# A change to a kernel

A Trainium2 kernel in Tile. Each change is traced through the code before it is run; then its result is given, and at the end why.

## The inputs

From the reference program:

~~~python
D_MODEL = 1024
BATCH = 1
SEQ = 256
DEPTH = 2
DN_HEADS = 8
DN_DK = 128
DN_DV = 128
DN_CONV = 4
DN_CHUNK = 64
SB_HEADS = 8
SB_DH = 64
SB_BLOCK = 128
D_FF = 3584
N_EXPERTS = 8
TOP_K = 2
MOE_BLOCK = 128
EPS = 1e-6
N_DENSE = (DEPTH + 1) // 2
N_MOE = DEPTH // 2
N_BRANCH = 2
DN_QK = DN_HEADS * DN_DK
DN_V = DN_HEADS * DN_DV
SB_W = SB_HEADS * SB_DH
_WIDTHS = (2 * DN_QK + DN_V, DN_V, DN_HEADS, DN_HEADS, SB_W, SB_W, SB_W, N_BRANCH * D_MODEL)
IN_COLS = sum(_WIDTHS)
SPLIT_AT = tuple(int(s) for s in np.cumsum(_WIDTHS)[:-1])
kernel_name = "hybrid_deltanet_stickbreaking_moe_adaln"
_drawn_inputs = setup_inputs
def setup_inputs(seed: int = 0) -> dict:
    key = jax.random.key(seed)
    ks = jax.random.split(key, 26)
    f32 = jnp.float32
    def nrm(k, shape, scale):
        return jax.random.normal(k, shape, f32) * scale
    L = DEPTH
    dt = jnp.exp(jax.random.uniform(ks[9], (L, DN_HEADS), f32, math.log(1e-3), math.log(1e-1)))
    return {
        "x": nrm(ks[0], (BATCH, SEQ, D_MODEL), 1.0),
        "c": nrm(ks[1], (BATCH, D_MODEL), 1.0),
        "ada_w": nrm(ks[2], (L, D_MODEL, 6 * D_MODEL), 0.5 * D_MODEL ** -0.5),
        "ada_b": nrm(ks[3], (L, 6 * D_MODEL), 0.02),
        "norm_mix": 1.0 + nrm(ks[4], (L, D_MODEL), 0.05),
        "norm_ffn": 1.0 + nrm(ks[5], (L, D_MODEL), 0.05),
        "w_in": nrm(ks[6], (L, D_MODEL, IN_COLS), D_MODEL ** -0.5),
        "conv_w": nrm(ks[7], (L, DN_CONV, 2 * DN_QK + DN_V), DN_CONV ** -0.5),
        "dn_a_log": jnp.log(jax.random.uniform(ks[8], (L, DN_HEADS), f32, 1.0, 16.0)),
        "dn_dt_bias": dt + jnp.log(-jnp.expm1(-dt)),
        "dn_out_norm": 1.0 + nrm(ks[10], (L, DN_DV), 0.05),
        "w_up_dn": nrm(ks[11], (L, DN_V, D_MODEL), DN_V ** -0.5),
        "w_up_sb": nrm(ks[12], (L, SB_W, D_MODEL), SB_W ** -0.5),
        "w_out": nrm(ks[13], (L, D_MODEL, D_MODEL), D_MODEL ** -0.5),
        "ffn_w1": nrm(ks[14], (N_DENSE, D_MODEL, D_FF), D_MODEL ** -0.5),
        "ffn_w3": nrm(ks[15], (N_DENSE, D_MODEL, D_FF), D_MODEL ** -0.5),
        "ffn_w2": nrm(ks[16], (N_DENSE, D_FF, D_MODEL), D_FF ** -0.5),
        "router_w": nrm(ks[17], (N_MOE, D_MODEL, N_EXPERTS), D_MODEL ** -0.5),
        "router_b": nrm(ks[18], (N_MOE, N_EXPERTS), 0.01),
        "moe_w1": nrm(ks[19], (N_MOE, N_EXPERTS, D_MODEL, D_FF), D_MODEL ** -0.5),
        "moe_w3": nrm(ks[20], (N_MOE, N_EXPERTS, D_MODEL, D_FF), D_MODEL ** -0.5),
        "moe_w2": nrm(ks[21], (N_MOE, N_EXPERTS, D_FF, D_MODEL), D_FF ** -0.5),
        "final_norm": 1.0 + nrm(ks[22], (D_MODEL,), 0.05),
    }
def setup_inputs(seed=0):
    import zlib
    import numpy as np
    out = dict(_drawn_inputs(seed))
    spreads = {}
    factors = {'norm_mix': 2.989, 'dn_out_norm': 5.083, 'router_b': 32.734, 'norm_ffn': 4.529}
    for name, (base, spread) in spreads.items():
        noise = np.random.default_rng([zlib.crc32(name.encode()), seed]).standard_normal(out[name].shape)
        drawn = base * np.exp(spread * noise) if base else spread * noise
        out[name] = __import__('jax').numpy.asarray(drawn.astype(out[name].dtype))
    for name, factor in factors.items():
        out[name] = (out[name] * factor).astype(out[name].dtype)
    return out
~~~

## The kernel

This version passes the check below. Parts that the changes do not touch are left out, as marked.

~~~python
from collections import deque
from contextlib import ExitStack, contextmanager
from itertools import chain
import numpy as np
import concourse.bass as bass
import concourse.tile as tile
from concourse import mybir
from concourse._compat import with_exitstack
F32 = mybir.dt.float32
F32R = mybir.dt.float32r
BF16 = mybir.dt.bfloat16
I32 = mybir.dt.int32
U32 = mybir.dt.uint32
AF = mybir.ActivationFunctionType
ALU = mybir.AluOpType
AX = mybir.AxisListType
P = 128
S = 256
D = 1024
KC = D // P
H = 8
HP = H // 2
CH = 64
NCH = S // CH
DEPTH = 2
DFF = 3584
NE = 8
SBH = 8
SBD = 64
EPS = 1e-6
NEG = -1e30
C_K, C_V, C_Z, C_BA, C_SQ, C_SK, C_SV, C_GD, C_GS = 1024, 2048, 3072, 4096, 4112, 4624, 5136, 5648, 6672
CST = {}
def constants():
    cols, at = [], 0
    def put(name, a):
        nonlocal at
        CST[name] = (at, at + a.shape[1])
        at += a.shape[1]
        cols.append(a.astype(np.float32))
# ... lines 41 to 54 left out
    tri = np.where(p < j, 0.0, NEG)
    put("mask", np.concatenate([tri, np.zeros((P, P)), tri], axis=1))
    return np.ascontiguousarray(np.concatenate(cols, axis=1))
_CST = constants()
@with_exitstack
def trunk_kernel(
    ctx: ExitStack,
    tc: tile.TileContext,
    x_in, c_in, ada_w, ada_b, norm_mix, norm_ffn, w_in, conv_w, dn_a_log, dn_dt_bias, dn_out_norm,
    w_up_dn, w_up_sb, w_out, ffn_w1, ffn_w3, ffn_w2, router_w, router_b, moe_w1, moe_w3, moe_w2,
    final_norm, cst_in, out, tap=lambda name, ap: None, stop=None,
):
    nc = tc.nc
    V, A, G, T = nc.vector, nc.scalar, nc.gpsimd, nc.tensor
    pc = ctx.enter_context(tc.tile_pool(name="pc", bufs=1))
    pw = ctx.enter_context(tc.tile_pool(name="pw", bufs=1))
    fixed = dict(raw=3, sm=28)
    phase_m = dict(hi=3, lo=3, r8=4, r4=2, f8=6, f4=6, t2=6, i2=5, s2=4, t2r=1)
    banks_m = dict(g=2, s=2, a=3, v=1)
    phase_f = dict(raw2=3, hi=6, lo=6, r8=2, f4=4, t2=4, t2r=4)
    phase_b = dict(raw2=2, hi=5, lo=5, r8=4, f8=1, f4=4, t2=5, t2r=4, xn=2, pe=4, pte=2)
    pools = dict(raw=pw, sm=pc)
    bufs = dict(fixed)
    uid = [0]
    def mk(tag, shape, dt=F32):
        uid[0] += 1
        import sys
        fr=sys._getframe(1)
        while fr.f_code.co_name in ('bank','sm'): fr=fr.f_back
        return pools[tag].tile(shape, dt, tag=tag, name=f"{tag}_{fr.f_code.co_name}{fr.f_lineno}_{uid[0]}", bufs=bufs[tag])
    @contextmanager
    def phase(name, tags, banks):
        with (
            tc.tile_pool(name=name, bufs=1) as pool,
            tc.tile_pool(name=name + "p", bufs=1, space=bass.MemoryType.PSUM) as pp,
        ):
            for t, n in tags.items():
                pools[t], bufs[t] = pool, n
            for t, n in banks.items():
                pools[t], bufs[t] = pp, n
            yield
        for t in tags:
            del pools[t]
    def bank(tag):
        return mk(tag, [P, 512])
    def sm(shape, dt=F32):
        n = int(np.prod(shape[1:]))
        t = mk("sm", [P, 16], dt)
        r = t[:, :n]
        if len(shape) == 3:
            r = r.rearrange("p (a b) -> p a b", b=shape[2])
        return r
    kept = CST["kept"][1]
    cst = pc.tile([P, kept], F32, tag="cst", name="cst")
    nc.scalar.dma_start(cst, cst_in[:, 0:kept])
    C = {k: cst[:, a:b] for k, (a, b) in CST.items() if b <= kept}
    ident = C["ident"]
    ones = pc.tile([P, P], F32, tag="ones", name="ones")
    G.memset(ones, 1.0)
    identb = pc.tile([P, P], BF16, tag="identb", name="identb")
    maskb = pc.tile([P, 3 * P], BF16, tag="maskb", name="maskb")
    A.copy(identb, ident)
    x = pc.tile([P, 2, D], F32, tag="x", name="x")
    nc.scalar.dma_start(x, x_in[0].rearrange("(b p) d -> p b d", p=P))
    cols = [pc.tile([P, 80], F32, tag=f"cols{l}", name=f"cols{l}") for l in range(DEPTH)]
    convc = [pc.tile([P, 4, 24], F32, tag=f"conv{l}", name=f"conv{l}") for l in range(DEPTH)]
    csil = pc.tile([P, KC], F32, tag="csil", name="csil")
    hrow = pc.tile([P, 2, 2 * H], F32, tag="hrow", name="hrow")
    def setup():
        mask = mk("t2", [P, 512])[:, : 3 * P]
        nc.scalar.dma_start(mask, cst_in[:, kept : kept + 3 * P])
        A.copy(maskb, mask)
        for l in range(DEPTH):
            rows = mk("t2", [P, 512])[:, :P]
            G.memset(rows, 0.0)
            nc.scalar.dma_start(rows[0:48, :], ada_b[l].rearrange("(r p) -> r p", p=P))
            nc.scalar.dma_start(rows[48:56, :], norm_mix[l].rearrange("(r p) -> r p", p=P))
            nc.scalar.dma_start(rows[56:64, :], norm_ffn[l].rearrange("(r p) -> r p", p=P))
            nc.scalar.dma_start(rows[64:65, :], dn_out_norm[l : l + 1, :])
            if l == 0:
                nc.scalar.dma_start(rows[65:73, :], c_in[0].rearrange("(r p) -> r p", p=P))
            rows2 = mk("t2", [P, 512])[:, :P]
            G.memset(rows2, 0.0)
            nc.scalar.dma_start(rows2[0:96, :], conv_w[l].rearrange("j (r p) -> (j r) p", p=P))
            ps = bank("a")
            T.transpose(ps[:, 0:P], rows, ident)
            T.transpose(ps[:, P : 2 * P], rows2, ident)
            V.tensor_copy(cols[l], ps[:, 0:80])
            V.tensor_copy(convc[l], ps[:, P : P + 96].rearrange("p (j r) -> p j r", r=24))
        A.activation(csil, cols[0][:, 65:73], AF.Silu)
        for l in range(DEPTH):
            nc.scalar.dma_start(hrow[:, l, 0:H], dn_dt_bias[l : l + 1, :].partition_broadcast(P))
            nc.scalar.dma_start(hrow[:, l, H : 2 * H], dn_a_log[l : l + 1, :].partition_broadcast(P))
    modc = [pc.tile([P, 48], F32, tag=f"mod{l}", name=f"mod{l}") for l in range(DEPTH)]
    def ada_unit(l, m, acc, q):
        raw = mk("raw", [P, 2048])
        rv = raw.rearrange("p (k n) -> p k n", n=D)
        nc.sync.dma_start(
            rv, ada_w[l, 256 * q : 256 * q + 256, m * D : (m + 1) * D].rearrange("(k p) n -> p k n", p=P)
        )
        for k in range(2):
            s = csil[:, 2 * q + k : 2 * q + k + 1]
            if q == 0 and k == 0:
                V.tensor_scalar(acc, rv[:, k, :], s, None, ALU.mult)
            else:
                V.scalar_tensor_tensor(acc, rv[:, k, :], s, acc, ALU.mult, ALU.add)
    def ada_end(l, m, acc):
        ps = bank("a")
        for j in range(KC):
            T.matmul(ps[:, j : j + 1], acc[:, j * P : (j + 1) * P], ones[:, 0:1], start=True, stop=True)
        V.tensor_add(modc[l][:, m * KC : (m + 1) * KC], ps[:, 0:KC], cols[l][:, m * KC : (m + 1) * KC])
    ada_todo = []
    def ada_queue(l, mods):
        for m in mods:
            acc = []
            for q in range(4):
                def unit(l=l, m=m, q=q, acc=acc):
                    if q == 0:
                        acc.append(mk("f4", [P, D]))
                    ada_unit(l, m, acc[0], q)
                    if q == 3:
                        ada_end(l, m, acc[0])
                ada_todo.append(unit)
    def ada_tick(n=1):
        for _ in range(n):
            if ada_todo:
                ada_todo.pop(0)()
    awc = [pc.tile([P, 2, KC], F32, tag=f"aw{l}", name=f"aw{l}") for l in range(DEPTH)]
    def rsqrt(v, shape):
        n = int(np.prod(shape[1:]))
        y, a, b = sm([P, n]), sm([P, n]), sm([P, n])
        V.tensor_scalar(y.bitcast(I32), v.bitcast(I32), -0.5, 1597463007.0, ALU.mult, ALU.add)
        for _ in range(3):
            V.tensor_mul(a, y, y)
            V.scalar_tensor_tensor(b, a, -0.5, v, ALU.mult, ALU.mult)
            V.scalar_tensor_tensor(y, b, 1.5, y, ALU.add, ALU.mult)
        return y
    turn = [0]
    def load(src, kc, n):
        turn[0] += 1
        raw = mk("raw2" if "raw2" in pools and turn[0] % 2 else "raw", [P, 2048])
        rv = raw[:, : kc * n].rearrange("p (k n) -> p k n", n=n)
        nc.sync.dma_start(rv, src)
        return rv
    def split(part, kc, n):
        hi = mk("hi", [P, 1024], F32R)
        lo = mk("lo", [P, 1024], F32R)
        hv = hi[:, : kc * n].rearrange("p (k n) -> p k n", n=n)
        lv = lo[:, : kc * n].rearrange("p (k n) -> p k n", n=n)
        A.copy(hv, part)
        V.tensor_sub(lv, part, hv.bitcast(F32))
        return hv, lv
    pieces = deque()
    def fill(n):
        for _ in range(n):
            while pieces and next(pieces[0], pieces) is pieces:
                pieces.popleft()
    def drain(gens):
        for g in gens:
            for _ in g:
                pass
    def until(g):
        while g in pieces:
            fill(1)
    def gemm_t(src, kc, n, act, each):
        xh, xl = act
        rv = load(src.rearrange("(k p) n -> p k n", p=P), kc, n)
        for b0 in range(n // 256):
            ps = bank("g")
            pv = ps.rearrange("p (b t) -> p b t", t=S)
            for b in range(2):
                cb = 2 * b0 + b
                hv, lv = split(rv[:, :, cb * P : (cb + 1) * P], kc, P)
                for k in range(kc):
                    T.matmul(pv[:, b, :], hv[:, k, :], xh[:, k, :], start=(k == 0), stop=False)
                    T.matmul(pv[:, b, :], hv[:, k, :], xl[:, k, :], start=False, stop=False)
                for k in range(kc):
                    T.matmul(pv[:, b, :], lv[:, k, :], xh[:, k, :], start=False, stop=(k == kc - 1))
                if b == 0:
                    yield
            each(b0, pv)
            yield
    def gemm_n(src, act, each):
        xh, xl = act
        rv = load(src.rearrange("(k p) n -> p k n", p=P), KC, 256)
        parts = [split(rv[:, 4 * q : 4 * q + 4, :], 4, 256) for q in range(2)]
        ps = bank("g")
        pv = ps.rearrange("p (b t) -> p b t", t=256)
        for b in range(2):
            w = slice(b * P, (b + 1) * P)
            for q, (hv, lv) in enumerate(parts):
                for i in range(4):
                    k = 4 * q + i
                    T.matmul(pv[:, b, :], xh[:, k, w], hv[:, i, :], start=(k == 0), stop=False)
                    T.matmul(pv[:, b, :], xl[:, k, w], hv[:, i, :], start=False, stop=False)
                for i in range(4):
                    k = 4 * q + i
                    T.matmul(pv[:, b, :], xh[:, k, w], lv[:, i, :], start=False, stop=(k == KC - 1))
            if b == 0:
                yield
        each(pv)
        yield
    def xnorm():
        ss = sm([P, 2])
        for b in range(2):
            junk = mk("f4", [P, D])
            A.activation(junk, x[:, b, :], AF.Square, accum_out=ss[:, b : b + 1])
        v = sm([P, 2])
        V.tensor_scalar(v, ss, 1.0 / D, EPS, ALU.mult, ALU.add)
        return rsqrt(v, [P, 2])
    def normed(l, first):
        m_sh, m_sc = (0, 1) if first else (3, 4)
        w0 = 48 if first else 56
        aw = awc[l][:, 0 if first else 1]
        V.scalar_tensor_tensor(
            aw, modc[l][:, m_sc * KC : (m_sc + 1) * KC], 1.0, cols[l][:, w0 : w0 + KC], ALU.add, ALU.mult
        )
        r = xnorm()
        hh = mk("r8", [P, KC, S], F32R)
        hl = mk("r8", [P, KC, S], F32R)
        xn = []
        for b in range(2):
            t = mk("f4", [P, D])
            V.tensor_scalar(t, x[:, b, :], r[:, b : b + 1], None, ALU.mult)
            xn.append(t)
        for g in range(KC // 2):
            ps = bank("a")
            pv = ps.rearrange("p (k t) -> p k t", t=S)
            for k in range(2):
                for b in range(2):
                    kc = 2 * g + k
                    T.transpose(pv[:, k, b * P : (b + 1) * P], xn[b][:, kc * P : (kc + 1) * P], ident)
            h32 = mk("t2", [P, 512]).rearrange("p (k t) -> p k t", t=S)
            for k in range(2):
                kc = 2 * g + k
                V.tensor_scalar(
                    h32[:, k, :], pv[:, k, :], aw[:, kc : kc + 1],
                    modc[l][:, m_sh * KC + kc : m_sh * KC + kc + 1], ALU.mult, ALU.add,
                )
            A.copy(hh[:, 2 * g : 2 * g + 2, :], h32)
            V.tensor_sub(hl[:, 2 * g : 2 * g + 2, :], h32, hh[:, 2 * g : 2 * g + 2, :].bitcast(F32))
        return (hh, hl), xn
    def gate_rows(l, m):
        gt = mk("f4", [P, D])
        for j in range(2):
            ps = bank("a")
            for i in range(4):
                kc = 4 * j + i
                dg = mk("t2", [P, 512])[:, :P]
                V.tensor_scalar(dg, ident, modc[l][:, m * KC + kc : m * KC + kc + 1], None, ALU.mult)
                T.matmul(ps[:, i * P : (i + 1) * P], ones, dg, start=True, stop=True)
            A.copy(gt[:, j * 512 : (j + 1) * 512], ps)
        return gt
    def mixer(l, act):
        wl = w_in[l]
        hh, hl = act
        bav = mk("t2", [P, 512])[:, : KC * 16].rearrange("p (k n) -> p k n", n=16)
        nc.scalar.dma_start(bav, wl[:, C_BA : C_BA + 16].rearrange("(k p) n -> p k n", p=P))
        bh, bl = (t.rearrange("p (k n) -> p k n", n=16) for t in mk("t2r", [P, 2, KC * 16], F32R).unbind(1)) \
            if False else [
                t[:, i].rearrange("p (k n) -> p k n", n=16)
                for t in [mk("t2r", [P, 2, KC * 16], F32R)] for i in range(2)
            ]
        A.copy(bh, bav)
        V.tensor_sub(bl, bav, bh.bitcast(F32))
        ps = bank("a")
        pba = ps[:, 0:32].rearrange("p (b n) -> p b n", n=16)
        for b in range(2):
            w = slice(b * P, (b + 1) * P)
            for k in range(KC):
                T.matmul(pba[:, b, :], hh[:, k, w], bh[:, k, :], start=(k == 0), stop=False)
                T.matmul(pba[:, b, :], hh[:, k, w], bl[:, k, :], start=False, stop=False)
                T.matmul(pba[:, b, :], hl[:, k, w], bh[:, k, :], start=False, stop=(k == KC - 1))
        bg = pc.tile([P, 2, 16], F32, tag="bg", name=f"bg{l}")
        e0, e1, e2 = sm([P, 2, H]), sm([P, 2, H]), sm([P, 2, H])
        A.activation(e0, pba[:, :, 0:H], AF.Exp, scale=-1.0)
        V.tensor_scalar(e0, e0, 1.0, None, ALU.add)
        V.reciprocal(bg[:, :, 0:H], e0)
        nega = sm([P, H])
        A.activation(nega, hrow[:, l, H : 2 * H], AF.Exp)
        V.tensor_tensor(e1, pba[:, :, H : 2 * H], hrow[:, l, 0:H].unsqueeze(1).broadcast_to([P, 2, H]), ALU.add)
        A.activation(e2, e1, AF.Abs)
        A.activation(e2, e2, AF.Exp, scale=-1.0)
        A.activation(e2, e2, AF.Ln, bias=1.0)
        V.scalar_tensor_tensor(e1, e1, 0.0, e2, ALU.max, ALU.add)
        V.scalar_tensor_tensor(
            bg[:, :, H : 2 * H], e1, -1.0, nega.unsqueeze(1).broadcast_to([P, 2, H]), ALU.mult, ALU.mult
        )
        hs = pc.tile([P, 6, HP, NCH], F32, tag="hs", name=f"hs{l}")
        pks = [bank("a")[:, 0:24].rearrange("p (k q n) -> p k q n", n=2, q=HP) for _ in range(2)]
        for n in range(NCH):
            pk = pks[n % 2]
            r = slice((n % 2) * CH, (n % 2) * CH + CH)
            for hp in range(2):
                o = slice(hp * CH, hp * CH + CH)
                bsl = bg[r, n // 2, hp : H : 2]
                gsl = bg[r, n // 2, H + hp : 2 * H : 2]
# ... lines 352 to 356 left out
        beta, gc, gl = hs[:, 0], hs[:, 1], hs[:, 2]
# ... lines 358 to 385 left out
        elast = pc.tile([P, NCH, H], F32, tag="elast", name=f"elast{l}")
# ... lines 387 to 389 left out
        A.activation(df, df, AF.Exp, scale=-1.0)
# ... lines 391 to 421 left out
        def natural(ct):
            ps = bank("v")
            pn = ps.rearrange("p (n d) -> p n d", d=P)
            for n in range(NCH):
                T.transpose(pn[:, n, :], ct[:, n].rearrange("p h c -> p (h c)"), ident)
            return pn
# ... lines 428 to 446 left out
        def on_q(p, pv):
            ct = qT[:, p]
            conv(pv, 2 * p, ct)
            rq = inv_norm(ct)
            V.tensor_scalar(rqs[:, p], rq, float(P**-0.5), None, ALU.mult)
        def on_v(p, pv):
            ct = mk("t2", [P, NCH, 2, CH])
            conv(pv, 16 + 2 * p, ct)
            pn = natural(ct)
            V.tensor_tensor(vb[:, p], pn, beta[:, p].unsqueeze(2).broadcast_to([P, NCH, P]), ALU.mult)
# ... lines 457 to 459 left out
        def proj(base, u, each):
            yield from gemm_t(wl[:, base + 256 * u : base + 256 * u + 256], KC, 256, act, lambda _, pv: each(u, pv))
        def z_unit(u):
            yield from proj(C_Z, u, lambda u, pv: A.activation(zs[:, 2 * u : 2 * u + 2, :], pv, AF.Silu))
            ada_tick()
# ... lines 465 to 471 left out
        def sk_unit(u):
            yield from proj(C_SK, u, lambda u, pv: A.copy(late["sqk"][:, 4 + 2 * u : 6 + 2 * u, :], pv))
        def sv_unit(u):
            yield from gemm_n(wl[:, C_SV + 256 * u : C_SV + 256 * u + 256], act,
                              lambda pv: A.copy(sv[:, :, 256 * u : 256 * u + 256], pv))
# ... lines 477 to 482 left out
        qk = mk("f4", [P, HP * NCH, CH])
        def inner(f, src, dec, dst):
            pv = bank("a").rearrange("p (i e) -> p i e", e=CH)
            for i in range(8):
# ... lines 487 to 586 left out
        def up_sb_unit(u):
            def each(b0, pv):
                ms = late["ms"][:, 4 * u + 2 * b0 : 4 * u + 2 * b0 + 2, :]
                V.scalar_tensor_tensor(ms, ms, 1.0, pv, ALU.add, ALU.mult)
            yield from gemm_t(w_up_sb[l][:, 512 * u : 512 * u + 512], 4, 512, (oh, ol), each)
            ada_tick()
# ... lines 593 to 604 left out
        for _ in range(6):
# ... lines 606 to 608 left out
        for _ in range(12):
# ... lines 610 to 683 left out
        for u in range(4):
            def on_dn(_, pv, u=u):
                w = slice(2 * u, 2 * u + 2)
                V.scalar_tensor_tensor(gd[:, w, :], gd[:, w, :], 1.0, pv, ALU.add, ALU.mult)
                V.tensor_add(ms[:, w, :], ms[:, w, :], gd[:, w, :])
                A.activation(mh[:, w, :], ms[:, w, :], AF.Copy, scale=0.5)
                V.scalar_tensor_tensor(
                    ml[:, w, :], ms[:, w, :], 0.5, mh[:, w, :].bitcast(F32), ALU.mult, ALU.subtract
                )
            drain([gemm_t(w_up_dn[l][:, 256 * u : 256 * u + 256], KC, 256, (th, tl), on_dn)])
            ada_tick()
        tap(f"mh{l}", mh.bitcast(F32))
        gt = gate_rows(l, 2)
        for u in range(4):
            def on_out(pv, u=u):
                w = slice(256 * u, 256 * u + 256)
                t = mk("t2", [P, 2, 256])
                V.tensor_tensor(t, pv, gt[:, w].unsqueeze(1).broadcast_to([P, 2, 256]), ALU.mult)
                V.tensor_add(x[:, :, w], x[:, :, w], t)
            drain([gemm_n(w_out[l][:, 256 * u : 256 * u + 256], (mh, ml), on_out)])
            ada_tick()
        tap(f"xm{l}", x)
    def ffn(l, j, act):
        acc = [[bank("a") for _ in range(2)] for _ in range(2)]
        NF = DFF // 256
        for f in range(NF):
            w = slice(256 * f, 256 * f + 256)
            sl = mk("t2", [P, 2, S])
            drain([gemm_t(ffn_w1[j][:, w], KC, 256, act, lambda _, pv: A.activation(sl, pv, AF.Silu))])
            gh = mk("t2r", [P, 512], F32R).rearrange("p (k t) -> p k t", t=S)
            gl = mk("t2r", [P, 512], F32R).rearrange("p (k t) -> p k t", t=S)
            def on3(_, pv):
                V.tensor_mul(sl, sl, pv)
                A.copy(gh, sl)
                V.tensor_sub(gl, sl, gh.bitcast(F32))
            drain([gemm_t(ffn_w3[j][:, w], KC, 256, act, on3)])
            rv = load(ffn_w2[j][w, :].rearrange("(k p) n -> p k n", p=P), 2, D)
            for k in range(2):
                hv, lv = split(rv[:, k : k + 1, :], 1, D)
                for b in range(2):
                    tw = slice(b * P, (b + 1) * P)
                    for nb in range(2):
                        nw = slice(512 * nb, 512 * nb + 512)
                        first, last = f == 0 and k == 0, f == NF - 1 and k == 1
                        T.matmul(acc[b][nb], gh[:, k, tw], hv[:, 0, nw], start=first, stop=False)
                        T.matmul(acc[b][nb], gh[:, k, tw], lv[:, 0, nw], start=False, stop=False)
                        T.matmul(acc[b][nb], gl[:, k, tw], hv[:, 0, nw], start=False, stop=last)
            ada_tick(2)
        gt = gate_rows(l, 5)
        for b in range(2):
            for nb in range(2):
                nw = slice(512 * nb, 512 * nb + 512)
                t = mk("t2", [P, 512])
                V.tensor_mul(t, acc[b][nb], gt[:, nw])
                V.tensor_add(x[:, b, nw], x[:, b, nw], t)
        tap(f"xf{l}", x)
    def route(j, act):
        hh, hl = act
        raw = mk("t2", [P, 512])
        rw = raw[:, : KC * NE].rearrange("p (k n) -> p k n", n=NE)
        nc.scalar.dma_start(rw, router_w[j].rearrange("(k p) n -> p k n", p=P))
        rb = pc.tile([P, NE], F32, tag="rb", name="rb")
        nc.scalar.dma_start(rb, router_b[j : j + 1, :].partition_broadcast(P))
        rh = mk("t2r", [P, 512], F32R)[:, : KC * NE].rearrange("p (k n) -> p k n", n=NE)
        rl = mk("t2r", [P, 512], F32R)[:, : KC * NE].rearrange("p (k n) -> p k n", n=NE)
        A.copy(rh, rw)
        V.tensor_sub(rl, rw, rh.bitcast(F32))
        ps = bank("a")
        pg = ps[:, 0 : 2 * NE].rearrange("p (b n) -> p b n", n=NE)
        for b in range(2):
            w = slice(b * P, (b + 1) * P)
            for k in range(KC):
                T.matmul(pg[:, b, :], hh[:, k, w], rh[:, k, :], start=(k == 0), stop=False)
                T.matmul(pg[:, b, :], hh[:, k, w], rl[:, k, :], start=False, stop=False)
                T.matmul(pg[:, b, :], hl[:, k, w], rh[:, k, :], start=False, stop=(k == KC - 1))
        rt = pc.tile([P, 6, 2, NE], F32, tag="rt", name="rt")
        lg, oa, wt, pos, tmp = (rt[:, i] for i in range(5))
        V.tensor_tensor(lg, pg, rb.unsqueeze(1).broadcast_to([P, 2, NE]), ALU.add)
        m8, i8 = sm([P, 2, NE]), sm([P, 2, NE], U32)
        for b in range(2):
            V.max(m8[:, b, :], lg[:, b, :])
            V.max_index(i8[:, b, :], m8[:, b, :], lg[:, b, :])
        top = sm([P, 2, 2])
        V.tensor_copy(top, i8[:, :, 0:2])
        wgt = sm([P, 2, 2])
        V.tensor_sub(wgt, m8[:, :, 0:2], m8[:, :, 0:1].broadcast_to([P, 2, 2]))
        A.activation(wgt, wgt, AF.Exp)
        den = sm([P, 2])
        V.tensor_reduce(den, wgt, AX.X, ALU.add)
        V.reciprocal(den, den)
        V.tensor_tensor(wgt, wgt, den.unsqueeze(2).broadcast_to([P, 2, 2]), ALU.mult)
        io = C["iota"][:, 0:NE]
        for b in range(2):
            V.tensor_scalar(oa[:, b, :], io, top[:, b, 0:1], None, ALU.is_equal)
            V.tensor_scalar(tmp[:, b, :], io, top[:, b, 1:2], None, ALU.is_equal)
            V.tensor_scalar(wt[:, b, :], oa[:, b, :], wgt[:, b, 0:1], None, ALU.mult)
            V.scalar_tensor_tensor(wt[:, b, :], tmp[:, b, :], wgt[:, b, 1:2], wt[:, b, :], ALU.mult, ALU.add)
        V.tensor_add(oa, oa, tmp)
        ps = bank("a")
        T.matmul(ps[:, 0:NE], C["before"], oa[:, 0, :], start=True, stop=True)
        T.matmul(ps[:, NE : 2 * NE], C["before"], oa[:, 1, :], start=True, stop=False)
        T.matmul(ps[:, NE : 2 * NE], ones, oa[:, 0, :], start=False, stop=True)
        V.tensor_copy(pos, ps[:, 0 : 2 * NE].rearrange("p (b n) -> p b n", n=NE))
        ps = bank("a")
        T.matmul(ps[:, 0:NE], ones, oa[:, 0, :], start=True, stop=False)
        T.matmul(ps[:, 0:NE], ones, oa[:, 1, :], start=False, stop=True)
        most = pc.tile([P, 1], F32, tag="most", name="most")
        mosti = pc.tile([P, 1], I32, tag="mosti", name="mosti")
        V.tensor_reduce(most, ps[:, 0:NE], AX.X, ALU.max)
        V.tensor_copy(mosti, most)
        return oa, wt, pos, mosti
    def experts(l, j, xnh, xnl, oa, wt, pos, fm, fresh):
        pes = {}
        def gather(e0):
# ... lines 798 to 807 left out
            for g in range(KC // 2):
                ps = bank("a")
                pv = ps.rearrange("p (k t) -> p k t", t=2 * P)
                for k in range(2):
                    kc = 2 * g + k
                    n = 0
                    for b in range(2):
                        for src in (xnh, xnl):
                            T.matmul(
                                pv[:, k, :], src[:, b, kc * P : (kc + 1) * P],
                                pe[:, b].rearrange("p e s -> p (e s)"),
                                start=(n == 0), stop=(n == 3),
                            )
                            n += 1
                h32 = mk("t2", [P, 512]).rearrange("p (k t) -> p k t", t=2 * P)
                for k in range(2):
                    kc = 2 * g + k
                    V.tensor_scalar(
                        h32[:, k, :], pv[:, k, :], awc[l][:, 1, kc : kc + 1],
                        modc[l][:, 3 * KC + kc : 3 * KC + kc + 1], ALU.mult, ALU.add,
                    )
                A.copy(gh[:, 2 * g : 2 * g + 2, :], h32)
                V.tensor_sub(gl[:, 2 * g : 2 * g + 2, :], h32, gh[:, 2 * g : 2 * g + 2, :].bitcast(F32))
            return gh, gl
        def halves(src, kc, n):
            rv = load(src.rearrange("(k p) n -> p k n", p=P), kc, n)
            for i in range(2):
                yield split(rv[:, i * kc // 2 : (i + 1) * kc // 2, :], kc // 2, n)
        def up(wsrc, xh, xl):
            ps = bank("g")
            for u in range(2):
                for i, (hv, lv) in enumerate(halves(wsrc[512 * u : 512 * u + 512, :], 4, 512)):
                    k0 = 4 * u + 2 * i
                    for k in range(2):
# ... lines 842 to 846 left out
        NF = DFF // 512
# ... lines 848 to 873 left out
        def turned(s1):
# ... lines 875 to 881 left out
            return gh, gl
        def down(e, f, gh, gl):
            ye = st[e][2]
            for u in range(2):
                r0 = 512 * f + 256 * u
                for i, (hv, lv) in enumerate(halves(moe_w2[j, e][r0 : r0 + 256, :], 2, D)):
                    kk = 2 * u + i
                    gs = slice(kk * P, (kk + 1) * P)
                    first, last = f == 0 and kk == 0, f == NF - 1 and kk == 3
                    for nb in range(2):
                        nw = slice(512 * nb, 512 * nb + 512)
                        T.matmul(ye[nb], gh[:, gs], hv[:, 0, nw], start=first, stop=False)
                        T.matmul(ye[nb], gl[:, gs], hv[:, 0, nw], start=False, stop=False)
                    for nb in range(2):
                        nw = slice(512 * nb, 512 * nb + 512)
                        T.matmul(ye[nb], gh[:, gs], lv[:, 0, nw], start=False, stop=last)
        def finish(e):
            pte, ws, ye = st.pop(e)
            yh = mk("f4", [P, D], F32R)
            yl = mk("f4", [P, D], F32R)
            for nb in range(2):
                nw = slice(512 * nb, 512 * nb + 512)
                A.activation(yh[:, nw], ye[nb], AF.Copy, scale=ws)
                V.scalar_tensor_tensor(yl[:, nw], ye[nb], ws, yh[:, nw].bitcast(F32), ALU.mult, ALU.subtract)
            for b in range(2):
                for nb in range(2):
                    nw = slice(512 * nb, 512 * nb + 512)
                    ps = bank("a")
                    T.matmul(ps, pte[:, b * P : (b + 1) * P], yh[:, nw], start=True, stop=False)
                    T.matmul(ps, pte[:, b * P : (b + 1) * P], yl[:, nw], start=False, stop=True)
                    if fresh and e == 0:
                        A.copy(fm[:, b, nw], ps)
                    else:
                        V.tensor_add(fm[:, b, nw], fm[:, b, nw], ps)
        gath = {0: gather(0)}
        late = None
        for e in range(NE):
            begin(e)
            for f in range(NF):
# ... lines 921 to 929 left out
                late = (e, f, s1)
                if e % 2 == 1 and f == 3 and e < NE - 1:
                    gath[(e + 1) // 2] = gather(e + 1)
        g = turned(late[2])
        down(late[0], late[1], *g)
        finish(late[0])
    def moe(l, j):
        act, xn = normed(l, False)
        xnh = mk("xn", [P, 2, D], F32R)
        xnl = mk("xn", [P, 2, D], F32R)
        for b in range(2):
            A.copy(xnh[:, b, :], xn[b])
            V.tensor_sub(xnl[:, b, :], xn[b], xnh[:, b, :].bitcast(F32))
        oa, wt, pos, most = route(j, act)
        fm = mk("f8", [P, 2, D])
        experts(l, j, xnh, xnl, oa, wt, pos, fm, True)
        many = nc.values_load(most[0:1, 0:1], min_val=0, max_val=S)
        with tc.If(many > P):
            V.tensor_scalar(pos, pos, float(-P), None, ALU.add)
            experts(l, j, xnh, xnl, oa, wt, pos, fm, False)
        gt = gate_rows(l, 5)
        for b in range(2):
            t = mk("f4", [P, D])
            V.tensor_mul(t, fm[:, b, :], gt)
            V.tensor_add(x[:, b, :], x[:, b, :], t)
    with phase("m0", phase_m, banks_m):
        setup()
        ada_queue(0, [0, 1])
        ada_tick(99)
        ada_queue(0, [2, 3, 4, 5])
        act, _ = normed(0, True)
        tap("h0", act[0].bitcast(F32))
        mixer(0, act)
        ada_tick(99)
    with phase("f0", phase_f, dict(g=3, a=5)):
        ada_queue(1, range(6))
        ffn(0, 0, normed(0, False)[0])
        ada_tick(99)
    if stop == "l0":
        nc.sync.dma_start(out[0].rearrange("(b p) d -> p b d", p=P), x)
        return
    with phase("m1", phase_m, banks_m):
        mixer(1, normed(1, True)[0])
    with phase("e1", phase_b, dict(g=2, a=6)):
        moe(1, 0)
        fn = mk("f4", [P, D])
        nc.scalar.dma_start(fn, final_norm.unsqueeze(0).partition_broadcast(P))
        r = xnorm()
        for b in range(2):
            V.scalar_tensor_tensor(x[:, b, :], x[:, b, :], r[:, b : b + 1], fn, ALU.mult, ALU.mult)
            nc.sync.dma_start(out[0].rearrange("(b p) d -> p b d", p=P)[:, b, :], x[:, b, :])
_INS = [
    "x", "c", "ada_w", "ada_b", "norm_mix", "norm_ffn", "w_in", "conv_w", "dn_a_log", "dn_dt_bias", "dn_out_norm",
    "w_up_dn", "w_up_sb", "w_out", "ffn_w1", "ffn_w3", "ffn_w2", "router_w", "router_b", "moe_w1", "moe_w3",
    "moe_w2", "final_norm",
]
_OUTS = [((1, S, D), "float32")]
def kernel(**inputs):
    import concourse.bacc as _bacc
    from concourse.bass_utils import run_bass_kernel_spmd as _run
    nc = _bacc.Bacc("TRN2", target_bir_lowering=False, num_devices=1)
    arrays, args = {}, []
    for name in _INS:
        a = np.ascontiguousarray(inputs[name])
        arrays[f"in_{name}_dram"] = a
        args.append(nc.dram_tensor(f"in_{name}_dram", a.shape, mybir.dt.from_np(a.dtype), kind="ExternalInput").ap())
    arrays["in_cst_dram"] = _CST
    args.append(nc.dram_tensor("in_cst_dram", _CST.shape, F32, kind="ExternalInput").ap())
    for i, (shape, dtype) in enumerate(_OUTS):
        dt = mybir.dt.from_np(np.dtype(dtype))
        args.append(nc.dram_tensor(f"out_{i}_dram", shape, dt, kind="ExternalOutput").ap())
    with tile.TileContext(nc) as tc:
        trunk_kernel(tc, *args)
    r = _run(nc, [arrays], core_ids=[0])
    return r.results[0]["out_0_dram"]
~~~

## The check

Each version is built for the chip and then run in the instruction-level simulator with its race detector on. The run must end, and the outputs must be finite and agree with the reference within bounds. A version can fail by a data race, a semaphore race, a deadlock, NaN or inf, wrong values, a read of memory that it has not written, or a refusal by the build. The simulator fills memory that was never written with NaN and refuses most reads of bytes that still belong to an earlier tile. Tile gives a tile its slot at its first write; tiles of one tag take their slots in the order in which the code first writes them, while other ready work may be reordered; a deadlock over slots is found when the kernel is built.

## Change 1, to the kernel above

~~~diff
--- before.py
+++ after.py
@@ -69,7 +69,7 @@
     pc = ctx.enter_context(tc.tile_pool(name="pc", bufs=1))
     pw = ctx.enter_context(tc.tile_pool(name="pw", bufs=1))
     fixed = dict(raw=3, sm=28)
-    phase_m = dict(hi=3, lo=3, r8=4, r4=2, f8=6, f4=6, t2=6, i2=5, s2=4, t2r=1)
+    phase_m = dict(hi=3, lo=3, r8=4, r4=2, f8=6, f4=6, t2=6, i2=5, s2=4)
     banks_m = dict(g=2, s=2, a=3, v=1)
     phase_f = dict(raw2=3, hi=6, lo=6, r8=2, f4=4, t2=4, t2r=4)
     phase_b = dict(raw2=2, hi=5, lo=5, r8=4, f8=1, f4=4, t2=5, t2r=4, xn=2, pe=4, pte=2)
@@ -104,6 +104,9 @@
         if len(shape) == 3:
             r = r.rearrange("p (a b) -> p a b", b=shape[2])
         return r
+    csil = pc.tile([P, KC], F32, tag="csil", name="csil")
+    nc.scalar.dma_start(csil, c_in[0].rearrange("(k p) -> p k", p=P))
+    A.activation(csil, csil, AF.Silu)
     kept = CST["kept"][1]
     cst = pc.tile([P, kept], F32, tag="cst", name="cst")
     nc.scalar.dma_start(cst, cst_in[:, 0:kept])
@@ -118,33 +121,28 @@
     nc.scalar.dma_start(x, x_in[0].rearrange("(b p) d -> p b d", p=P))
     cols = [pc.tile([P, 80], F32, tag=f"cols{l}", name=f"cols{l}") for l in range(DEPTH)]
     convc = [pc.tile([P, 4, 24], F32, tag=f"conv{l}", name=f"conv{l}") for l in range(DEPTH)]
-    csil = pc.tile([P, KC], F32, tag="csil", name="csil")
     hrow = pc.tile([P, 2, 2 * H], F32, tag="hrow", name="hrow")
-    def setup():
-        mask = mk("t2", [P, 512])[:, : 3 * P]
-        nc.scalar.dma_start(mask, cst_in[:, kept : kept + 3 * P])
-        A.copy(maskb, mask)
-        for l in range(DEPTH):
-            rows = mk("t2", [P, 512])[:, :P]
-            G.memset(rows, 0.0)
-            nc.scalar.dma_start(rows[0:48, :], ada_b[l].rearrange("(r p) -> r p", p=P))
-            nc.scalar.dma_start(rows[48:56, :], norm_mix[l].rearrange("(r p) -> r p", p=P))
-            nc.scalar.dma_start(rows[56:64, :], norm_ffn[l].rearrange("(r p) -> r p", p=P))
-            nc.scalar.dma_start(rows[64:65, :], dn_out_norm[l : l + 1, :])
-            if l == 0:
-                nc.scalar.dma_start(rows[65:73, :], c_in[0].rearrange("(r p) -> r p", p=P))
-            rows2 = mk("t2", [P, 512])[:, :P]
-            G.memset(rows2, 0.0)
-            nc.scalar.dma_start(rows2[0:96, :], conv_w[l].rearrange("j (r p) -> (j r) p", p=P))
-            ps = bank("a")
-            T.transpose(ps[:, 0:P], rows, ident)
-            T.transpose(ps[:, P : 2 * P], rows2, ident)
-            V.tensor_copy(cols[l], ps[:, 0:80])
-            V.tensor_copy(convc[l], ps[:, P : P + 96].rearrange("p (j r) -> p j r", r=24))
-        A.activation(csil, cols[0][:, 65:73], AF.Silu)
-        for l in range(DEPTH):
-            nc.scalar.dma_start(hrow[:, l, 0:H], dn_dt_bias[l : l + 1, :].partition_broadcast(P))
-            nc.scalar.dma_start(hrow[:, l, H : 2 * H], dn_a_log[l : l + 1, :].partition_broadcast(P))
+    def setup(l):
+        if l == 0:
+            mask = mk("t2", [P, 512])[:, : 3 * P]
+            nc.scalar.dma_start(mask, cst_in[:, kept : kept + 3 * P])
+            A.copy(maskb, mask)
+        rows = mk("t2", [P, 512])[:, :P]
+        G.memset(rows, 0.0)
+        nc.scalar.dma_start(rows[0:48, :], ada_b[l].rearrange("(r p) -> r p", p=P))
+        nc.scalar.dma_start(rows[48:56, :], norm_mix[l].rearrange("(r p) -> r p", p=P))
+        nc.scalar.dma_start(rows[56:64, :], norm_ffn[l].rearrange("(r p) -> r p", p=P))
+        nc.scalar.dma_start(rows[64:65, :], dn_out_norm[l : l + 1, :])
+        rows2 = mk("t2", [P, 512])[:, :P]
+        G.memset(rows2, 0.0)
+        nc.scalar.dma_start(rows2[0:96, :], conv_w[l].rearrange("j (r p) -> (j r) p", p=P))
+        ps = bank("a")
+        T.transpose(ps[:, 0:P], rows, ident)
+        T.transpose(ps[:, P : 2 * P], rows2, ident)
+        V.tensor_copy(cols[l], ps[:, 0:80])
+        V.tensor_copy(convc[l], ps[:, P : P + 96].rearrange("p (j r) -> p j r", r=24))
+        nc.scalar.dma_start(hrow[:, l, 0:H], dn_dt_bias[l : l + 1, :].partition_broadcast(P))
+        nc.scalar.dma_start(hrow[:, l, H : 2 * H], dn_a_log[l : l + 1, :].partition_broadcast(P))
     modc = [pc.tile([P, 48], F32, tag=f"mod{l}", name=f"mod{l}") for l in range(DEPTH)]
     def ada_unit(l, m, acc, q):
         raw = mk("raw", [P, 2048])
@@ -227,6 +225,7 @@
                 hv, lv = split(rv[:, :, cb * P : (cb + 1) * P], kc, P)
                 for k in range(kc):
                     T.matmul(pv[:, b, :], hv[:, k, :], xh[:, k, :], start=(k == 0), stop=False)
+                for k in range(kc):
                     T.matmul(pv[:, b, :], hv[:, k, :], xl[:, k, :], start=False, stop=False)
                 for k in range(kc):
                     T.matmul(pv[:, b, :], lv[:, k, :], xh[:, k, :], start=False, stop=(k == kc - 1))
@@ -254,29 +253,32 @@
                 yield
         each(pv)
         yield
-    def xnorm():
-        ss = sm([P, 2])
+    ssp = pc.tile([P, 2, 4], F32, tag="ssp", name="ssp")
+    def sumsq(b, w, part):
+        junk = mk("t2", [P, 512])[:, : w.stop - w.start]
+        A.activation(junk, x[:, b, w], AF.Square, accum_out=ssp[:, b, part : part + 1])
+    def inv_rms(parts):
+        v = sm([P, 2])
+        V.tensor_reduce(v, ssp[:, :, 0:parts], AX.X, ALU.add)
+        V.tensor_scalar(v, v, 1.0 / D, EPS, ALU.mult, ALU.add)
+        return rsqrt(v, [P, 2])
+    def unit_rows(parts):
+        r = inv_rms(parts)
+        xn = []
         for b in range(2):
-            junk = mk("f4", [P, D])
-            A.activation(junk, x[:, b, :], AF.Square, accum_out=ss[:, b : b + 1])
-        v = sm([P, 2])
-        V.tensor_scalar(v, ss, 1.0 / D, EPS, ALU.mult, ALU.add)
-        return rsqrt(v, [P, 2])
-    def normed(l, first):
+            t = mk("f4", [P, D])
+            V.tensor_scalar(t, x[:, b, :], r[:, b : b + 1], None, ALU.mult)
+            xn.append(t)
+        return xn
+    def normed(l, first, xn):
         m_sh, m_sc = (0, 1) if first else (3, 4)
         w0 = 48 if first else 56
         aw = awc[l][:, 0 if first else 1]
         V.scalar_tensor_tensor(
             aw, modc[l][:, m_sc * KC : (m_sc + 1) * KC], 1.0, cols[l][:, w0 : w0 + KC], ALU.add, ALU.mult
         )
-        r = xnorm()
         hh = mk("r8", [P, KC, S], F32R)
         hl = mk("r8", [P, KC, S], F32R)
-        xn = []
-        for b in range(2):
-            t = mk("f4", [P, D])
-            V.tensor_scalar(t, x[:, b, :], r[:, b : b + 1], None, ALU.mult)
-            xn.append(t)
         for g in range(KC // 2):
             ps = bank("a")
             pv = ps.rearrange("p (k t) -> p k t", t=S)
@@ -285,15 +287,35 @@
                     kc = 2 * g + k
                     T.transpose(pv[:, k, b * P : (b + 1) * P], xn[b][:, kc * P : (kc + 1) * P], ident)
             h32 = mk("t2", [P, 512]).rearrange("p (k t) -> p k t", t=S)
-            for k in range(2):
-                kc = 2 * g + k
-                V.tensor_scalar(
-                    h32[:, k, :], pv[:, k, :], aw[:, kc : kc + 1],
-                    modc[l][:, m_sh * KC + kc : m_sh * KC + kc + 1], ALU.mult, ALU.add,
-                )
-            A.copy(hh[:, 2 * g : 2 * g + 2, :], h32)
-            V.tensor_sub(hl[:, 2 * g : 2 * g + 2, :], h32, hh[:, 2 * g : 2 * g + 2, :].bitcast(F32))
-        return (hh, hl), xn
+            affine(hh[:, 2 * g : 2 * g + 2, :], hl[:, 2 * g : 2 * g + 2, :], h32, pv, l, 0 if first else 1, m_sh, 2 * g)
+        return hh, hl
+    def affine(hi, lo, h32, pv, l, i, m_sh, kc0):
+        for k in range(2):
+            aw = awc[l][:, i, kc0 + k : kc0 + k + 1]
+            sh = modc[l][:, m_sh * KC + kc0 + k : m_sh * KC + kc0 + k + 1]
+            A.activation(hi[:, k, :], pv[:, k, :], AF.Identity, bias=sh, scale=aw)
+            V.tensor_scalar(h32[:, k, :], pv[:, k, :], aw, sh, ALU.mult, ALU.add)
+        V.tensor_sub(lo, h32, hi.bitcast(F32))
+    def narrow_weights(src, n):
+        raw = mk("t2", [P, 512])[:, : KC * n].rearrange("p (k n) -> p k n", n=n)
+        nc.scalar.dma_start(raw, src.rearrange("(k p) n -> p k n", p=P))
+        w = mk("hi", [P, 1024], F32R)
+        G.memset(w.bitcast(F32), 0.0)
+        wv = w.rearrange("p (k n) -> p k n", n=P)
+        A.copy(wv[:, :, 0:n], raw)
+        V.tensor_sub(wv[:, :, n : 2 * n], raw, wv[:, :, 0:n].bitcast(F32))
+        return wv
+    def narrow(wv, n, act):
+        ps = bank("a")
+        for i, part in enumerate(act):
+            for k in range(KC):
+                T.matmul(ps[:, 0:S], wv[:, k, :], part[:, k, :], start=(i == 0 and k == 0), stop=(i == 1 and k == KC - 1))
+        t = mk("t2", [P, 512])
+        A.copy(t[0 : 2 * n, 0:S], ps[0 : 2 * n, 0:S])
+        ps = bank("a")
+        for b in range(2):
+            T.transpose(ps[:, 2 * n * b : 2 * n * (b + 1)], t[0 : 2 * n, b * P : (b + 1) * P], ident[0 : 2 * n, 0 : 2 * n])
+        return ps[:, 0 : 4 * n].rearrange("p (b h n) -> p b n h", b=2, h=2)
     def gate_rows(l, m):
         gt = mk("f4", [P, D])
         for j in range(2):
@@ -305,34 +327,18 @@
                 T.matmul(ps[:, i * P : (i + 1) * P], ones, dg, start=True, stop=True)
             A.copy(gt[:, j * 512 : (j + 1) * 512], ps)
         return gt
-    def mixer(l, act):
+    def mixer(l, act, wba):
         wl = w_in[l]
-        hh, hl = act
-        bav = mk("t2", [P, 512])[:, : KC * 16].rearrange("p (k n) -> p k n", n=16)
-        nc.scalar.dma_start(bav, wl[:, C_BA : C_BA + 16].rearrange("(k p) n -> p k n", p=P))
-        bh, bl = (t.rearrange("p (k n) -> p k n", n=16) for t in mk("t2r", [P, 2, KC * 16], F32R).unbind(1)) \
-            if False else [
-                t[:, i].rearrange("p (k n) -> p k n", n=16)
-                for t in [mk("t2r", [P, 2, KC * 16], F32R)] for i in range(2)
-            ]
-        A.copy(bh, bav)
-        V.tensor_sub(bl, bav, bh.bitcast(F32))
-        ps = bank("a")
-        pba = ps[:, 0:32].rearrange("p (b n) -> p b n", n=16)
-        for b in range(2):
-            w = slice(b * P, (b + 1) * P)
-            for k in range(KC):
-                T.matmul(pba[:, b, :], hh[:, k, w], bh[:, k, :], start=(k == 0), stop=False)
-                T.matmul(pba[:, b, :], hh[:, k, w], bl[:, k, :], start=False, stop=False)
-                T.matmul(pba[:, b, :], hl[:, k, w], bh[:, k, :], start=False, stop=(k == KC - 1))
+        ba = pc.tile([P, 2, 16], F32, tag="ba", name=f"ba{l}")
+        V.tensor_reduce(ba, narrow(wba, 16, act), AX.X, ALU.add)
         bg = pc.tile([P, 2, 16], F32, tag="bg", name=f"bg{l}")
         e0, e1, e2 = sm([P, 2, H]), sm([P, 2, H]), sm([P, 2, H])
-        A.activation(e0, pba[:, :, 0:H], AF.Exp, scale=-1.0)
+        A.activation(e0, ba[:, :, 0:H], AF.Exp, scale=-1.0)
         V.tensor_scalar(e0, e0, 1.0, None, ALU.add)
         V.reciprocal(bg[:, :, 0:H], e0)
         nega = sm([P, H])
         A.activation(nega, hrow[:, l, H : 2 * H], AF.Exp)
-        V.tensor_tensor(e1, pba[:, :, H : 2 * H], hrow[:, l, 0:H].unsqueeze(1).broadcast_to([P, 2, H]), ALU.add)
+        V.tensor_tensor(e1, ba[:, :, H : 2 * H], hrow[:, l, 0:H].unsqueeze(1).broadcast_to([P, 2, H]), ALU.add)
         A.activation(e2, e1, AF.Abs)
         A.activation(e2, e2, AF.Exp, scale=-1.0)
         A.activation(e2, e2, AF.Ln, bias=1.0)
@@ -700,10 +706,13 @@
                 t = mk("t2", [P, 2, 256])
                 V.tensor_tensor(t, pv, gt[:, w].unsqueeze(1).broadcast_to([P, 2, 256]), ALU.mult)
                 V.tensor_add(x[:, :, w], x[:, :, w], t)
+                for b in range(2):
+                    sumsq(b, w, u)
             drain([gemm_n(w_out[l][:, 256 * u : 256 * u + 256], (mh, ml), on_out)])
             ada_tick()
         tap(f"xm{l}", x)
     def ffn(l, j, act):
+        gt = gate_rows(l, 5)
         acc = [[bank("a") for _ in range(2)] for _ in range(2)]
         NF = DFF // 256
         for f in range(NF):
@@ -729,36 +738,21 @@
                         T.matmul(acc[b][nb], gh[:, k, tw], lv[:, 0, nw], start=False, stop=False)
                         T.matmul(acc[b][nb], gl[:, k, tw], hv[:, 0, nw], start=False, stop=last)
             ada_tick(2)
-        gt = gate_rows(l, 5)
         for b in range(2):
             for nb in range(2):
                 nw = slice(512 * nb, 512 * nb + 512)
                 t = mk("t2", [P, 512])
                 V.tensor_mul(t, acc[b][nb], gt[:, nw])
                 V.tensor_add(x[:, b, nw], x[:, b, nw], t)
+                sumsq(b, nw, nb)
         tap(f"xf{l}", x)
-    def route(j, act):
-        hh, hl = act
-        raw = mk("t2", [P, 512])
-        rw = raw[:, : KC * NE].rearrange("p (k n) -> p k n", n=NE)
-        nc.scalar.dma_start(rw, router_w[j].rearrange("(k p) n -> p k n", p=P))
+    def route(j, act, wr):
         rb = pc.tile([P, NE], F32, tag="rb", name="rb")
         nc.scalar.dma_start(rb, router_b[j : j + 1, :].partition_broadcast(P))
-        rh = mk("t2r", [P, 512], F32R)[:, : KC * NE].rearrange("p (k n) -> p k n", n=NE)
-        rl = mk("t2r", [P, 512], F32R)[:, : KC * NE].rearrange("p (k n) -> p k n", n=NE)
-        A.copy(rh, rw)
-        V.tensor_sub(rl, rw, rh.bitcast(F32))
-        ps = bank("a")
-        pg = ps[:, 0 : 2 * NE].rearrange("p (b n) -> p b n", n=NE)
-        for b in range(2):
-            w = slice(b * P, (b + 1) * P)
-            for k in range(KC):
-                T.matmul(pg[:, b, :], hh[:, k, w], rh[:, k, :], start=(k == 0), stop=False)
-                T.matmul(pg[:, b, :], hh[:, k, w], rl[:, k, :], start=False, stop=False)
-                T.matmul(pg[:, b, :], hl[:, k, w], rh[:, k, :], start=False, stop=(k == KC - 1))
         rt = pc.tile([P, 6, 2, NE], F32, tag="rt", name="rt")
         lg, oa, wt, pos, tmp = (rt[:, i] for i in range(5))
-        V.tensor_tensor(lg, pg, rb.unsqueeze(1).broadcast_to([P, 2, NE]), ALU.add)
+        V.tensor_reduce(lg, narrow(wr, NE, act), AX.X, ALU.add)
+        V.tensor_tensor(lg, lg, rb.unsqueeze(1).broadcast_to([P, 2, NE]), ALU.add)
         m8, i8 = sm([P, 2, NE]), sm([P, 2, NE], U32)
         for b in range(2):
             V.max(m8[:, b, :], lg[:, b, :])
@@ -820,14 +814,7 @@
                             )
                             n += 1
                 h32 = mk("t2", [P, 512]).rearrange("p (k t) -> p k t", t=2 * P)
-                for k in range(2):
-                    kc = 2 * g + k
-                    V.tensor_scalar(
-                        h32[:, k, :], pv[:, k, :], awc[l][:, 1, kc : kc + 1],
-                        modc[l][:, 3 * KC + kc : 3 * KC + kc + 1], ALU.mult, ALU.add,
-                    )
-                A.copy(gh[:, 2 * g : 2 * g + 2, :], h32)
-                V.tensor_sub(gl[:, 2 * g : 2 * g + 2, :], h32, gh[:, 2 * g : 2 * g + 2, :].bitcast(F32))
+                affine(gh[:, 2 * g : 2 * g + 2, :], gl[:, 2 * g : 2 * g + 2, :], h32, pv, l, 1, 3, 2 * g)
             return gh, gl
         def halves(src, kc, n):
             rv = load(src.rearrange("(k p) n -> p k n", p=P), kc, n)
@@ -934,13 +921,15 @@
         down(late[0], late[1], *g)
         finish(late[0])
     def moe(l, j):
-        act, xn = normed(l, False)
+        wr = narrow_weights(router_w[j], NE)
+        xn = unit_rows(4)
+        act = normed(l, False, xn)
         xnh = mk("xn", [P, 2, D], F32R)
         xnl = mk("xn", [P, 2, D], F32R)
         for b in range(2):
             A.copy(xnh[:, b, :], xn[b])
             V.tensor_sub(xnl[:, b, :], xn[b], xnh[:, b, :].bitcast(F32))
-        oa, wt, pos, most = route(j, act)
+        oa, wt, pos, most = route(j, act, wr)
         fm = mk("f8", [P, 2, D])
         experts(l, j, xnh, xnl, oa, wt, pos, fm, True)
         many = nc.values_load(most[0:1, 0:1], min_val=0, max_val=S)
@@ -950,31 +939,41 @@
         gt = gate_rows(l, 5)
         for b in range(2):
             t = mk("f4", [P, D])
-            V.tensor_mul(t, fm[:, b, :], gt)
-            V.tensor_add(x[:, b, :], x[:, b, :], t)
+            for h in range(2):
+                w = slice(512 * h, 512 * h + 512)
+                V.tensor_mul(t[:, w], fm[:, b, w], gt[:, w])
+                V.tensor_add(x[:, b, w], x[:, b, w], t[:, w])
+                sumsq(b, w, h)
     with phase("m0", phase_m, banks_m):
-        setup()
-        ada_queue(0, [0, 1])
+        for b in range(2):
+            for h in range(2):
+                sumsq(b, slice(512 * h, 512 * h + 512), h)
+        xn = unit_rows(2)
+        ada_queue(0, [1, 0])
         ada_tick(99)
+        setup(0)
+        wba = narrow_weights(w_in[0][:, C_BA : C_BA + 16], 16)
+        act = normed(0, True, xn)
+        tap("h0", act[0].bitcast(F32))
+        setup(1)
         ada_queue(0, [2, 3, 4, 5])
-        act, _ = normed(0, True)
-        tap("h0", act[0].bitcast(F32))
-        mixer(0, act)
+        mixer(0, act, wba)
         ada_tick(99)
     with phase("f0", phase_f, dict(g=3, a=5)):
         ada_queue(1, range(6))
-        ffn(0, 0, normed(0, False)[0])
+        ffn(0, 0, normed(0, False, unit_rows(4)))
         ada_tick(99)
     if stop == "l0":
         nc.sync.dma_start(out[0].rearrange("(b p) d -> p b d", p=P), x)
         return
     with phase("m1", phase_m, banks_m):
-        mixer(1, normed(1, True)[0])
+        wba = narrow_weights(w_in[1][:, C_BA : C_BA + 16], 16)
+        mixer(1, normed(1, True, unit_rows(2)), wba)
     with phase("e1", phase_b, dict(g=2, a=6)):
         moe(1, 0)
         fn = mk("f4", [P, D])
         nc.scalar.dma_start(fn, final_norm.unsqueeze(0).partition_broadcast(P))
-        r = xnorm()
+        r = inv_rms(2)
         for b in range(2):
             V.scalar_tensor_tensor(x[:, b, :], x[:, b, :], r[:, b : b + 1], fn, ALU.mult, ALU.mult)
             nc.sync.dma_start(out[0].rearrange("(b p) d -> p b d", p=P)[:, b, :], x[:, b, :])
@@ -998,7 +997,7 @@
     for i, (shape, dtype) in enumerate(_OUTS):
         dt = mybir.dt.from_np(np.dtype(dtype))
         args.append(nc.dram_tensor(f"out_{i}_dram", shape, dt, kind="ExternalOutput").ap())
-    with tile.TileContext(nc) as tc:
+    with tile.TileContext(nc, schedule_with_timeline_sim=True) as tc:
         trunk_kernel(tc, *args)
     r = _run(nc, [arrays], core_ids=[0])
     return r.results[0]["out_0_dram"]
~~~

### Trace

1. Hunks, in order.
- `phase_m` drops `t2r=1`.
- `csil` is allocated earlier, loaded straight from `c_in` and passed through Silu in place.
- `setup()` becomes `setup(l)`. It loses the `c_in` rows, and the `hrow` loads move inside it.
- `gemm_t` issues all `xh` products of a block, then all `xl` products.
- `xnorm` is replaced by the persistent `ssp` [128, 2, 4], `sumsq`, `inv_rms` and `unit_rows`. Junk moves from `f4` to `t2`.
- `normed` takes `xn`; `affine` writes hi on ScalarE and h32 and lo on VectorE.
- `narrow_weights` and `narrow` are new, using tags `hi`, `t2` and `a`.
- `mixer` reads a new `ba` tile and takes `wba`; `route` takes `wr`.
- `w_out`, `ffn` and `moe` add `sumsq` calls; `ffn` calls `gate_rows` before its accumulators.
- `experts` uses `affine`.
- The `m0` body is reordered, and the other phases pass the new arguments.
- `TileContext` gets `schedule_with_timeline_sim=True`.

2. `csil`. The DMA writes all of [128, 8] with element p of column k equal to c[128k + p]. The old path transposed rows 65 to 72 and gave the same layout. `A.activation(csil, csil, AF.Silu)` reads what the DMA wrote, and `ada_unit` reads columns 2q + k, at most 7. The `cols` columns 65 to 72 now hold transposed zeros from `G.memset(rows, 0.0)`, and the printed lines no longer read them. Nothing is left unwritten here.

3. `gemm_t`. With kc = 8, start is set at k = 0 of the first loop only and stop at k = 7 of the third. The same 24 products reach `pv[:, b, :]`. Block b = 1 starts only after block 0's last product, as before. The Trainium skill's PSUM page says that a start clears bits over a bank while leaving data; block 0 is complete by then, so its sum survives.

4. `ssp`. Does each `unit_rows` or `inv_rms` read only parts just written? In `m0`, two 512-wide parts are followed by `unit_rows(2)`. The mixer writes u = 0..3, followed by `unit_rows(4)` in `f0`. `ffn` writes nb = 0, 1, followed by `unit_rows(2)` in `m1`. Mixer 1 writes four, read by `unit_rows(4)` in `moe`. `moe` writes h = 0, 1, read by `inv_rms(2)`. Each read covers the full width of 1024 exactly once. The counts match.

5. `affine`. hi is Identity of aw·pv + sh into F32R; h32 is the same affine form in fp32 on VectorE, and lo = h32 − hi. Any small difference between the engines is taken up by lo, because hi + lo equals h32 up to lo's rounding. PSUM is read by two engines on one bank, and Tile serializes a same-bank pair. Closed.

6. `narrow`. The weight tile is [128, 8, 128]: columns 0..n hold hi, n..2n hold lo, and the rest are zeros from `G.memset`. For n = 16 the matmul writes [128, 256], start at i = 0, k = 0 and stop at i = 1, k = 7. Rows 0..32 are copied to `t`; two transposes of [32, 128] give [128, 32] each, using `ident[0:32, 0:32]`. The view "p (b h n) -> p b n h" with b = 2, h = 2 and n = 16 covers 64 columns, and the reduce over h yields [128, 2, 16] for `ba`. For n = 8 the result is [128, 2, 8] for `lg`. Every element read was written, and the shapes agree.

7. Slots in `f0`. `f4` has 4: two from `unit_rows`, one `gt`, one ada accumulator. `gate_rows` takes two `a` banks before the four `acc` banks, and copies them out with `A.copy`, so they free. The fifth bank serves `ada_end`. In `m0`, `f4` has 6; before the mixer it holds two xn and two ada accumulators. No slot cycle appears there.

8. The `m0` order is now run by hand. After four `sumsq` calls and `unit_rows(2)`, the lines are `ada_queue(0, [1, 0])`, `ada_tick(99)`, then `setup(0)`. The queue holds 8 units, q = 0..3 for m = 1 and then for m = 0. `ada_tick(99)` pops all 8 immediately while the code is traced. Do any of them need something that `setup(0)` writes?

9. First trip: m = 1, q = 0 makes `acc`, loads `raw` and multiplies by `csil[:, 0:1]`, which step 2 shows to be written. Middle trip: q = 2 adds columns 4 and 5. Last trip for m = 1: q = 3 adds columns 6 and 7, and then `if q == 3: ada_end(l, m, acc[0])` runs. The matmuls read `acc` and `ones`, both written. The last line is `V.tensor_add(modc[l][:, m * KC : (m + 1) * KC], ps[:, 0:KC], cols[l][:, m * KC : (m + 1) * KC])`. With l = 0 and m = 1 it reads `cols[0][:, 8:16]`; with m = 0 it reads `cols[0][:, 0:8]`.

10. Who writes `cols[0]` before that? The only printed writer is `V.tensor_copy(cols[l], ps[:, 0:80])` in `setup(l)`. The old body called `setup()` before `ada_tick(99)`. The new body calls `setup(0)` after it. `ada_end` lies in no hunk: the hunk that starts at old line 118 ends at the first lines of `ada_unit`, and the next begins at old line 227, inside `gemm_t`. So its bias read stays.

11. Can scheduling save it? Tile records dependencies in the order of tracing. The `tensor_add` is traced before the `tensor_copy`, so the pair is a read followed by a later write, and the copy may be held behind the add but never supplies it. `cols[0]` is a `pc` tile under its own tag, and Tile gives it a slot only at its first write, which comes later. The add therefore reads [128, 8] fp32 of a tile with no contents, twice, on every schedule. If the bytes were let through they would be NaN fill: `modc[0]` columns 0..15 would feed `aw` and `sh` in `normed(0, True, xn)`, then h0.

12. Remaining places. The second `ada_queue(0, [2, 3, 4, 5])` is ticked inside the mixer after `setup(0)`, so its `cols[0]` reads are served. `ada_queue(1, range(6))` in `f0` follows `setup(1)`. `hrow[:, 0]` and `maskb` are written by `setup(0)` before the mixer. Whether a left-out mixer line still uses `t2r` is not shown, and the effect of `schedule_with_timeline_sim` is not known from the printed lines.

13. Weighing. The arithmetic changes of steps 3 to 6 hold. The fault of steps 9 to 11 is certain and lies near the start of the program, ahead of any output. The forecast is a refused read of `cols[0]`, memory never written when `ada_end` reads it. NaN is the next possibility, if that read is not caught itself.

Verdict before the run: it reads memory that it has not written, or goes out of bounds (chance of passing: 3 in 100).

### Result

The version read memory that it had not written, or went out of bounds.

~~~text
RuntimeError: Attempt to read data for sbuf tensor cols0_73 (id: 12) accessed memory that's uninitialized
~~~

## Trying a fix

Steps 8 to 11 of the trace already found this. The tensor `cols0_73` is `cols[0]`, whose bias slices `cols[0][:, 8:16]` and `cols[0][:, 0:8]` are read by `ada_end`. A repair has to trace `setup(0)` ahead of `ada_tick(99)`, keeping the new modulation order and the early `unit_rows(2)`.

~~~diff
--- before.py
+++ after.py
@@ -950,7 +950,7 @@
                 sumsq(b, slice(512 * h, 512 * h + 512), h)
         xn = unit_rows(2)
+        setup(0)
         ada_queue(0, [1, 0])
         ada_tick(99)
-        setup(0)
         wba = narrow_weights(w_in[0][:, C_BA : C_BA + 16], 16)
         act = normed(0, True, xn)
~~~

`setup(0)` needs only its DMAs, `ident`, two or three `t2` tiles and one `a` bank, all of which drain without the ada units, so `ada_end` finds `cols[0]` written and no slot cycle is added. Layer 1 reads its `cols` after `setup(1)`. The remaining risk is a second fault hidden behind the first: a later slot or race problem in `narrow`, the merged `sumsq` calls, left-out lines or the timeline scheduling. The printed counts speak for a pass. Chance of passing: 85 in 100.

The patched version passed the check.

The run confirms that `cols[0]` is written before `ada_end` adds it, and that no second fault showed behind the first; the patched version was not run on a chip. The patch cures the fault with an order that the add needs. It gives up only the change's place for `setup(0)` after the tick, and keeps the early `unit_rows(2)` and the order `[1, 0]`. One pass proves no single hunk alone. Two wordings of the try need mending. `setup(0)` takes exactly three `t2` tiles: the mask, `rows` and `rows2`. The `sumsq` calls are not merged: each covers one part of a row, and `inv_rms` sums the parts.

## Why change 1 failed

The check and its message give the rule: memory must be written before it is read. Dependencies follow the order of tracing, so a writer traced after its reader supplies nothing. Before the change, the whole of `setup()` was traced ahead of `ada_tick(99)`, and that protected the same `ada_end` line.

A chip would be harmed too, by the code itself (not run): the adds would take whatever SBUF held as the bias of `modc[0]` columns 0 to 15, which `normed(0, True, xn)` uses as shift and scale.

The trace in hindsight. The forecast was right, and by the real cause. Steps 8 to 11 decided it, and they hold.

Step 1 is false in "the `hrow` loads move inside it": those loads already stood in the old `setup()`, in a second `for l in range(DEPTH)` loop; the change merges that loop into the per-layer body. Its `gemm_t` line is loose too: only the `hv` products with `xh` come before the `xl` products, while the `lv` products with `xh` still come last. The verdict uses neither.

The result settles step 13's doubt between a refused read and NaN. Step 12's doubts about `t2r` and `schedule_with_timeline_sim` are settled for this check by the patched version, which keeps both edits and passes; the trace guessed at neither.

To carry over. When a change moves a setup call past a point where queued closures are run, open each closure to its last unit and check that every tile it reads has a writer traced earlier, including reads in functions outside the diff.
